# A change to a kernel

A Trainium2 kernel in Tile for eight cores. Each change is traced through the code before it is run; then its result is given, and at the end why.

## The inputs

From the reference program:

~~~python
D_MODEL = 1024
BATCH = 1
SEQ = 1024
DEPTH = 1
GRID_W = 64
CTX_LEN = 256
CHUNK = 128
Q_BLOCK = 128
EPS = 1e-6
ROPE_THETA = 10000.0
N_MOD = 6
A_HEADS = 4
A_HEAD_DIM = 64
A_WIDTH = A_HEADS * A_HEAD_DIM
ATT_Q_HEADS = 8
ATT_KV_HEADS = 2
ATT_HEAD_DIM = 64
ATT_REP = ATT_Q_HEADS // ATT_KV_HEADS
ATT_WIDTH = ATT_Q_HEADS * ATT_HEAD_DIM
ATT_KV_WIDTH = ATT_KV_HEADS * ATT_HEAD_DIM
ATT_SCALE = ATT_HEAD_DIM ** -0.5
ROPE_AXIS_DIM = ATT_HEAD_DIM // 2
ROPE_AXIS_FREQS = ROPE_AXIS_DIM // 2
C_WIDTH = 256
D_MIX = A_WIDTH + ATT_WIDTH + C_WIDTH
D_FF = 2816
OFF_AU = 0
OFF_AV = OFF_AU + A_WIDTH
OFF_Q = OFF_AV + A_WIDTH
OFF_K = OFF_Q + ATT_WIDTH
OFF_V = OFF_K + ATT_KV_WIDTH
OFF_CB = OFF_V + ATT_KV_WIDTH
OFF_CC = OFF_CB + C_WIDTH
OFF_CH = OFF_CC + C_WIDTH
D_IN = OFF_CH + C_WIDTH
kernel_name = "hybrid_parallel_heads_diffusion_trunk"
_first_inputs = setup_float32
~~~

The reference program's inputs, by name, type and shape, before any split over the cores:

~~~text
x: bfloat16 [1, 1024, 1024]
c: bfloat16 [1, 1024]
ctx: bfloat16 [1, 256, 1024]
c_ctx: bfloat16 [1024]
w_mod: bfloat16 [1, 1024, 6144]
b_mod: bfloat16 [1, 6144]
norm1_g: bfloat16 [1, 1024]
w_in: bfloat16 [1, 1024, 2048]
q_norm_g: bfloat16 [1, 64]
k_norm_g: bfloat16 [1, 64]
gmlp_w: bfloat16 [1, 4, 128, 128]
gmlp_b: bfloat16 [1, 4, 128]
conv_c_w: bfloat16 [1, 3, 256]
w_out: bfloat16 [1, 1024, 1024]
norm2_g: bfloat16 [1, 1024]
ffn_up: bfloat16 [1, 1024, 5632]
ffn_conv_w: bfloat16 [1, 3, 5632]
ffn_down: bfloat16 [1, 2816, 1024]
final_g: bfloat16 [1024]
~~~

## The kernel

This version passes the check below. Parts that the changes do not touch are left out, as marked.

~~~python
import numpy as np
import ml_dtypes
from contextlib import ExitStack
from concourse import mybir, bass
from concourse.libnrt import PhysicalAddress, get_dma_mask_from_physical, logical_to_physical_core_id
BF = mybir.dt.bfloat16
F32 = mybir.dt.float32
ALU = mybir.AluOpType
AF = mybir.ActivationFunctionType
AX = mybir.AxisListType
PSUM = bass.MemoryType.PSUM
G8 = [list(range(8))]
EPS = 1e-6
DEPTH = 3
def input_shard_spec():
    return {}
def _tables():
    t = np.arange(1024)
    row, col = (t // 64).astype(np.float64), (t % 64).astype(np.float64)
    inv = 10000.0 ** (-2.0 * np.arange(16) / 32.0)
    ang = np.stack([row[:, None] * inv, col[:, None] * inv], axis=1)
    c, s = np.cos(ang), np.sin(ang)
    cf = np.stack([c, c], axis=2).reshape(1024, 64)
    sf = np.stack([-s, s], axis=2).reshape(1024, 64)
    return np.concatenate([cf, sf], axis=1).astype(np.float32)
def _masks():
    m = np.zeros((8, 18), np.float32)
    for r in range(8):
        if r > 0:
            m[r, r - 1] = 1.0
            m[r, 16] = 1.0
        if r < 7:
            m[r, 8 + r + 1] = 1.0
            m[r, 17] = 1.0
    return m
def kernel(tc, ins, outs):
# ... lines 37 to 57 left out
    SYNC = mybir.DependencyInfo(mybir.DependencyClass.Sync, mybir.DependencyReason.DATA)
    def after(a, b):
        tc.add_manual_dep(a.ins, b.ins.name, SYNC, reason="order")
    es = ExitStack()
    with es:
        es.enter_context(tc.manual_schedule())
        wp = es.enter_context(tc.sbuf_pool(name="wp", bufs=1))
        cp = es.enter_context(tc.sbuf_pool(name="cp", bufs=1))
        er_cm = tc.sbuf_pool(name="er", bufs=1)
        er = er_cm.__enter__()
        ps1 = tc.tile_pool(name="ps1", bufs=1, space=PSUM)
        p1 = ps1.__enter__()
        win = wp.tile([128, 8, 2048], BF, name="win", offset=0)
        wm1 = wp.tile([128, 8, 256], BF, name="wm1", offset=32768)
        wm2 = wp.tile([128, 8, 512], BF, name="wm2", offset=36864)
        wout = wp.tile([128, 8, 1024], BF, name="wout", offset=45056)
        cx = [wp.tile([128, 1024], BF, name=f"cx{t}", offset=135168 + 2048 * t) for t in range(2)]
        cv = er.tile([128, 2, 8], BF, name="cv")
        xt = cp.tile([128, 1024], BF, name="xt")
        ident = cp.tile([128, 128], BF, name="ident")
        stream = []
        def wload(dst, src, hold=None):
            d = sp.dma_start(dst, src)
            if len(stream) >= DEPTH:
                after(d, stream[-DEPTH])
            if hold is not None:
                after(d, hold)
            stream.append(d)
# ... lines 86 to 89 left out
        r1 = er.tile([10, 128], BF, name="r1")
# ... lines 91 to 97 left out
        qg = cp.tile([128, 2, 64], BF, name="qg")
        pool.dma_start(qg[:, 0, :], ins["q_norm_g"][0:1, :].partition_broadcast(128))
        pool.dma_start(qg[:, 1, :], ins["k_norm_g"][0:1, :].partition_broadcast(128))
        rope = er.tile([128, 128], F32, name="rope")
        pool.dma_start(rope[:], rope_d[bass.ds(pid * 128, 128), :])
        mk = cp.tile([128, 18], F32, name="mk")
        pool.dma_start(mk[:], mask_d[bass.ds(pid, 1), :].partition_broadcast(128))
        r2 = er.tile([18, 128], BF, name="r2")
# ... lines 106 to 108 left out
        ones = cp.tile([128, 128], BF, name="ones")
        dve.memset(ones[:], 1.0)
        wz = cp.tile([128, 512], BF, name="wz")
        dve.memset(wz[:], 0.0)
        epsb = cp.tile([128, 1], F32, name="epsb")
        dve.memset(epsb[:], EPS)
        one = cp.tile([128, 1], F32, name="one")
        dve.memset(one[:], 1.0)
        wps = p1.tile([128, 512], F32, name="wps")
        def warm(n, dst=None):
            for _ in range(n):
                pe.matmul(wps[:] if dst is None else dst, lhsT=ones[:], rhs=wz[:], start=True, stop=True)
        def rsq(dst, src):
            act.activation(dst, src, AF.Ln, bias=epsb[0:src.shape[0], :])
            return act.activation(dst, dst, AF.Exp, scale=-0.5)
        th = er.tile([128, 2, 8], F32, name="th")
        dve.tensor_scalar(th[:], cv[:], -1.0, 80.0, ALU.mult, ALU.min)
        ssq = cp.tile([128, 4], F32, name="ssq")
        rs = cp.tile([128, 4], F32, name="rs")
        junk = cp.tile([128, 1024], BF, name="junk")
        sc = cp.tile([128, 2, 8], BF, name="sc")
# ... lines 130 to 138 left out
        r1t = cp.tile([128, 10], F32, name="r1t")
        g1n, bm1 = r1t[:, 0:8], r1t[:, 8:10]
        xn = wp.tile([128, 1024], BF, name="xn", offset=129536)
        cxn = [wp.tile([128, 1024], BF, name=f"cxn{t}", offset=139264 + 2048 * t) for t in range(2)]
        hT = er.tile([128, 8, 130], BF, name="hT")
        hcT = wp.tile([128, 8, 256], BF, name="hcT", offset=147456)
        xT = cp.tile([128, 8, 128], BF, name="xT")
        xnT = er.tile([128, 8, 128], BF, name="xnT")
        cxT = wp.tile([128, 8, 256], BF, name="cxT", offset=143360)
        def trans8(src, dsts, engs):
            for half in range(2):
                tp = p1.tile([128, 4, 128], BF, name="tp", tag="tp", bufs=4)
                for k in range(4):
                    kk = half * 4 + k
                    pe.transpose(tp[:, k, :], src[:, kk * 128:(kk + 1) * 128], ident[:])
                (act.copy if engs[half] else dve.tensor_copy)(dsts(half), tp[:])
        dve.tensor_scalar(cxn[0][:], cx[0][:], rs[:, 2:3], None, ALU.mult)
        xni = dve.tensor_scalar(xn[:], xt[:], rs[:, 0:1], None, ALU.mult)
        r1p = p1.tile([128, 10], BF, name="r1p", tag="tp", bufs=4)
        pe.transpose(r1p[:], r1[:], ident[0:10, 0:10])
        dve.tensor_copy(r1t[:], r1p[:])
        gm = p1.tile([128, 2, 2], F32, name="gm", tag="pj", bufs=3)
# ... lines 161 to 163 left out
        m1 = cp.tile([128, 2, 2], F32, name="m1")
        M1 = cp.tile([128, 8, 2, 2], F32, name="M1")
        m1i = dve.tensor_tensor(m1[:], gm[:], bm1.unsqueeze(2).to_broadcast([128, 2, 2]), ALU.add)
        with tc.collective(replica_groups=G8, shared_outs=[M1[:]], sems=1) as cc:
            inc = cc.remote_dma_broadcast_einops(M1[:], m1[:], remote_sem=cc.sems[0], repeat="R p t v -> S p R t v")
            cc.wait_inc(cc.sems[0], inc, acquire=[M1[:]])
        win_q = win[:, :, 512:1024]
        wload(cx[1][:], ctx_d[128:256, :], hold=m1i)
        for k in range(2):
            wload(win[:, k * 4:k * 4 + 4, 512:1024], win_v[:, k * 4:k * 4 + 4, 512:1024])
        r3 = er.tile([44, 3, 128], BF, name="r3")
        pool.dma_start(r3[:], f_cw.rearrange("w (t p) -> t w p", p=128))
        gw = er.tile([128, 4, 128], BF, name="gw")
        pool.dma_start(gw[:], ins["gmlp_w"][0].rearrange("h p q -> p h q"))
        rc = er.tile([128, 2, 2, 64], F32, name="rc")
        for i in (1, 0):
            s_ = 0.125 if i == 0 else 1.0
            dve.scalar_tensor_tensor(rc[:, i, 0, :], rope[:, 0:64], s_, qg[:, i, :], ALU.mult, ALU.mult)
            gsw = qg[:, i, :].rearrange("p (a h f) -> p a h f", a=2, h=2)
            osw = rc[:, i, 1, :].rearrange("p (a h f) -> p a h f", a=2, h=2)
            rsw = rope[:, 64:128].rearrange("p (a h f) -> p a h f", a=2, h=2)
            for hh in range(2):
                dve.scalar_tensor_tensor(osw[:, :, hh, :], rsw[:, :, hh, :], s_, gsw[:, :, 1 - hh, :], ALU.mult, ALU.mult)
        trans8(xn, lambda h: xnT[:, h * 4:h * 4 + 4, :], (0, 0))
        trans8(cxn[0], lambda h: cxT[:, h * 4:h * 4 + 4, 0:128], (1, 1))
        trans8(xt, lambda h: xT[:, h * 4:h * 4 + 4, :], (1, 0))
        warm(3)
        M1v = M1[:].rearrange("p r t v -> p (r t) v")
        A1 = cp.tile([128, 8, 2], F32, name="A1")
        dve.scalar_tensor_tensor(A1[:], M1v[:, 8:16, :], 1.0, g1n.unsqueeze(2).to_broadcast([128, 8, 2]), ALU.add, ALU.mult)
        def modul(dst, src, k, v, on_act):
            if on_act:
                act.activation(dst, src, AF.Identity, scale=A1[:, k, v:v + 1], bias=M1v[:, k, v:v + 1])
            else:
                dve.tensor_scalar(dst, src, A1[:, k, v:v + 1], M1v[:, k, v:v + 1], ALU.mult, ALU.add)
        for k in range(8):
            modul(hT[:, k, 1:129], xnT[:, k, :], k, 0, k % 3 == 1)
        act.activation(junk[:], cx[1][:], AF.Square, scale=1.0 / 32, accum_out=ssq[:, 3:4])
        kv = p1.tile([128, 256], F32, name="kv", tag="pj", bufs=3)
        for k in range(8):
            pe.matmul(kv[:], lhsT=hT[:, k, 1:129], rhs=win[:, k, 1024:1280], start=(k == 0), stop=(k == 7))
        kvs = cp.tile([128, 272], BF, name="kvs")
        KV = cp.tile([128, 8, 272], BF, name="KV")
        for e in range(2):
            pool.tensor_copy(kvs[:, 256 + 8 * e:264 + 8 * e], hT[:, :, 1 + 127 * e])
        def rope_pre(e, dst, src, b_, nh, i):
            av_ = dst.rearrange("p (h d) -> p h d", d=64)
            s3 = src.rearrange("p (h d) -> p h d", d=64)
            e.tensor_tensor(av_, s3, rc[:, i, 0, :].unsqueeze(1).to_broadcast([128, nh, 64]), ALU.mult)
            s5 = src.rearrange("p (h a t f) -> p h a t f", a=2, t=2, f=16)
            b5 = b_.rearrange("p (h a t f) -> p h a t f", a=2, t=2, f=16)
            r4 = rc[:, i, 1, :].rearrange("p (a t f) -> p a t f", a=2, t=2)
            for t in range(2):
                e.tensor_tensor(b5[:, :, :, t, :], s5[:, :, :, 1 - t, :],
                                r4[:, :, t, :].unsqueeze(1).to_broadcast([128, nh, 2, 16]), ALU.mult)
            return e.tensor_tensor(dst, dst, b_, ALU.add)
        s1 = er.tile([128, 16], F32, name="s1")
        kvf = er.tile([128, 256], F32, name="kvf")
        act.copy(kvf[:], kv[:])
        for g in range(2):
            act.activation(junk[:, g * 64:g * 64 + 64], kvf[:, g * 64:g * 64 + 64], AF.Square, scale=0.125, accum_out=s1[:, 12 + g:13 + g])
        pool.tensor_copy(kvs[:, 128:256], kvf[:, 128:256])
        kn = er.tile([128, 128], F32, name="kn")
        kr = er.tile([128, 128], BF, name="kr")
        rb = er.tile([128, 512], F32, name="rb")
        rope_pre(dve, kn[:], kvf[:, 0:128], rb[:, 0:128], 2, 1)
        rsq(s1[:, 12:14], s1[:, 12:14])
        rsq(rs[:, 3:4], ssq[:, 3:4])
        dve.tensor_tensor(kr[:].rearrange("p (h d) -> p h d", d=64), kn[:].rearrange("p (h d) -> p h d", d=64),
                          s1[:, 12:14].unsqueeze(2).to_broadcast([128, 2, 64]), ALU.mult)
        dve.tensor_scalar(cxn[1][:], cx[1][:], rs[:, 3:4], None, ALU.mult)
        warm(3)
        tk = p1.tile([128, 128], BF, name="tk", tag="tp", bufs=4)
        pe.transpose(tk[:], kr[:], ident[:])
        kvi = dve.tensor_copy(kvs[:, 0:128], tk[:])
        with tc.collective(replica_groups=G8, shared_outs=[KV[:]], sems=1) as cc:
            inc = cc.remote_dma_broadcast_einops(KV[:], kvs[:], remote_sem=cc.sems[0], repeat="R p f -> S p R f")
            cc.wait_inc(cc.sems[0], inc, acquire=[KV[:]])
        gbr = cp.tile([4, 128], BF, name="gbr")
        pool.dma_start(gbr[:], ins["gmlp_b"][0])
        selt = cp.tile([4, 2, 128], BF, name="selt")
        pool.dma_start(selt[:], sel_d[:, :, :])
        for c in (256, 0, 1280, 1536, 1792):
            wload(win[:, :, c:c + 256], win_v[:, :, c:c + 256], hold=kvi if c == 256 else None)
        wm2_v = w_mod[:, bass.ds(pid * 512 + 2048, 512)].rearrange("(p j) n -> p j n", p=128)
        for h in range(2):
            wload(wm2[:, h * 4:h * 4 + 4, :], wm2_v[:, h * 4:h * 4 + 4, :])
        wout_v = w_out.rearrange("(k p) n -> p k n", p=128)
        for h in range(4):
# ... lines 253 to 256 left out
        def load_up(i, hold=None):
            t = wp.tile([128, 8, 2, 256], BF, name=f"wup{i}", offset=45056 + 16384 + i * 8192)
            for a in range(2):
                wload(t[:, :, a, :], up_v[:, :, a, i * 256:(i + 1) * 256], hold=hold if a == 0 else None)
            wup.append(t)
        def load_dn(i):
            t = wp.tile([128, 2, 1024], BF, name=f"wdn{i}", offset=i * 4096)
            wload(t[:], dn_v[:, 2 * i:2 * i + 2, :])
            wdn.append(t)
        qf = er.tile([128, 512], F32, name="qf")
        qn = wp.tile([128, 512], F32, name="qn", offset=133120)
        qr = er.tile([128, 512], BF, name="qr")
        sq = er.tile([128, 512], F32, name="sq")
        trans8(cxn[1], lambda h: cxT[:, h * 4:h * 4 + 4, 128:256], (1, 1))
        qp = p1.tile([128, 512], F32, name="qp", tag="pj", bufs=3)
        for k in range(8):
            pe.matmul(qp[:].rearrange("p (j g d) -> p j g d", g=2, d=64), lhsT=hT[:, k, 1:129],
                      rhs=win_q[:, k, :].rearrange("p (g j d) -> p j g d", g=2, d=64), start=(k == 0), stop=(k == 7))
        for k in range(8):
            modul(hcT[:, k, :], cxT[:, k, :], k, 1, k in (1, 4))
        kvc = []
        for t in range(2):
            kvc.append(p1.tile([128, 256], F32, name=f"kvc{t}", tag="pj", bufs=3))
            for k in range(8):
                pe.matmul(kvc[t][:], lhsT=hcT[:, k, t * 128:(t + 1) * 128], rhs=win[:, k, 1024:1280], start=(k == 0), stop=(k == 7))
        for h in range(2):
            act.copy(qf[:, h * 256:h * 256 + 256], qp[:, h * 256:h * 256 + 256])
        act.activation(sq[:], qf[:], AF.Square, scale=0.125)
        kcf = er.tile([128, 2, 256], F32, name="kcf")
        for t in range(2):
            act.copy(kcf[:, t, :], kvc[t][:])
        rope_pre(pool, qn[:, 256:512], qf[:, 256:512], rb[:, 256:512], 4, 0)
        rope_pre(dve, qn[:, 0:256], qf[:, 0:256], rb[:, 0:256], 4, 0)
        QT = [cp.tile([128, 2, 128], BF, name=f"QT{i}") for i in range(2)]
        def q_norm(e, h):
            e.tensor_tensor(qr[:, h * 256:h * 256 + 256].rearrange("p (h d) -> p h d", d=64),
                            qn[:, h * 256:h * 256 + 256].rearrange("p (h d) -> p h d", d=64),
                            s1[:, h * 4:h * 4 + 4].unsqueeze(2).to_broadcast([128, 4, 64]), ALU.mult)
        def q_trans(h, tq):
            for j in range(2):
                pe.transpose(tq[:, j, :], qr[:, h * 256 + j * 128:h * 256 + j * 128 + 128], ident[:])
            dve.tensor_copy(QT[h][:], tq)
        KcT = cp.tile([128, 256], BF, name="KcT")
        Vc = cp.tile([128, 2, 128], BF, name="Vc")
        kcb = er.tile([128, 2, 2, 64], BF, name="kcb")
        mixT = cp.tile([128, 8, 128], BF, name="mixT")
        wsT = cp.tile([128, 4, 128], BF, name="wsT")
        tw = p1.tile([128, 4, 128], BF, name="tw", tag="tp", bufs=4)
        for h in range(4):
            pe.transpose(tw[:, h, :], gw[:, h, :], ident[:])
        r2p = p1.tile([128, 18], BF, name="r2p", tag="tp", bufs=4)
        pe.transpose(r2p[:], r2[:], ident[0:18, 0:18])
        r3p = p1.tile([128, 3, 44], BF, name="r3p", tag="tp", bufs=4)
        for w in range(3):
            pe.transpose(r3p[:, w, :], r3[:, w, :], ident[0:44, 0:44])
        sqc = er.tile([128, 2, 128], F32, name="sqc")
        act.activation(sqc[:], kcf[:, :, 0:128], AF.Square, scale=0.125)
        dve.tensor_reduce(s1[:, 8:12], sqc[:].rearrange("p t (h d) -> p (t h) d", d=64), AX.X, ALU.add)
        dve.tensor_reduce(s1[:, 0:8], sq[:].rearrange("p (h d) -> p h d", d=64), AX.X, ALU.add)
        rsq(s1[:, 0:12], s1[:, 0:12])
        q_norm(dve, 0)
        q_norm(pool, 1)
        q_trans(0, p1.tile([128, 2, 128], BF, name="tq", tag="tp", bufs=4)[:])
        for t in range(2):
            for g in range(2):
                dve.scalar_tensor_tensor(kcb[:, t, g, :], kcf[:, t, g * 64:g * 64 + 64], s1[:, 8 + 2 * t + g:9 + 2 * t + g],
                                         qg[:, 1, :], ALU.mult, ALU.mult)
        pool.tensor_copy(Vc[:], kcf[:, :, 128:256])
        tk2 = p1.tile([128, 2, 128], BF, name="tk2", tag="tp", bufs=4)
        for t in range(2):
            pe.transpose(tk2[:, t, :], kcb[:, t, :, :], ident[:])
        dve.tensor_copy(KcT[:], tk2[:].rearrange("p t n -> p (t n)"))
        r2t = cp.tile([128, 18], F32, name="r2t")
        act.copy(r2t[:], r2p[:])
        bm2, g2n = r2t[:, 0:4], r2t[:, 4:12]
        ccw = r2t[:, 12:18].rearrange("p (w t) -> p w t", w=3)
        fcwf = cp.tile([128, 3, 44], F32, name="fcwf")
        act.copy(fcwf[:], r3p[:])
        act.copy(wsT[:], tw[:])
        def halo(dst, src, tmp, red):
            for s in range(2):
                dve.tensor_tensor(tmp[:, s, :, :], src(s), mk[:, s * 8:(s + 1) * 8].unsqueeze(1).to_broadcast([128, 8, 8]), ALU.mult)
            dve.tensor_reduce(red, tmp, AX.X, ALU.add)
            dve.tensor_copy(dst[:, :, 0], red[:, 0, :])
            dve.tensor_copy(dst[:, :, 129], red[:, 1, :])
        ht_ = cp.tile([128, 2, 8, 8], F32, name="ht_")
        hr_ = cp.tile([128, 2, 8], F32, name="hr_")
        def projT(dsts, c0, n):
            for t in range(2):
                for k in range(8):
                    pe.matmul(dsts[t], lhsT=win[:, k, c0 + t * 128:c0 + (t + 1) * 128],
                              rhs=hT[:, k, 0:130] if n == 130 else hT[:, k, 1:129], start=(k == 0), stop=(k == 7))
        m2 = cp.tile([128, 4], F32, name="m2")
        M2 = cp.tile([128, 8, 4], F32, name="M2")
        M2v = M2[:].rearrange("p r t -> p (r t)")
        G1 = M2v[:, 0:8]
        B2 = M2v[:, 8:16]
        A2 = cp.tile([128, 8], F32, name="A2")
# ... lines 355 to 358 left out
        ps2 = tc.tile_pool(name="ps2", bufs=1, space=PSUM, reuse_waits="tile")
        p2 = ps2.__enter__()
        SS = [p2.tile([128, 1536], F32, name=f"S{i}", offset=6144 * i) for i in range(2)]
        TT = [p2.tile([128, 512], F32, name=f"T{i}", offset=12288 + 2048 * i) for i in range(2)]
        Sb = [SS[i][:, 0:1280] for i in range(2)]
        pt0 = TT[0][:, 0:256].bitcast(BF).rearrange("p (t n) -> p t n", n=128)
        pt1 = TT[1][:, 0:384].bitcast(BF).rearrange("p (t n) -> p t n", n=128)
        Oa = TT[0][:, 256:512].rearrange("p (j g d) -> p j g d", g=2, d=64)
        Oc = TT[1][:, 384:512].rearrange("p (g d) -> p g d", g=2)
        Op = [Oa[:, 0, :, :], Oa[:, 1, :, :], Oc, Oa[:, 0, :, :]]
        Pb = [wp.tile([128, 1280], BF, name=f"P{i}", offset=126976 + i * 2560) for i in range(2)]
        PTb = [wp.tile([128, 10, 128], BF, name=f"PT{i}", offset=135168 + i * 2560) for i in range(2)]
        sums = cp.tile([128, 8], F32, name="sums")
        nmx = cp.tile([128, 8], F32, name="nmx")
        rin = cp.tile([128, 8], F32, name="rin")
        Ob = cp.tile([128, 8, 64], BF, name="Ob")
        def scores(n):
            j, g = n // 2, n % 2
            pr = slice(g * 64, g * 64 + 64)
            S = Sb[n % 2]
            q_ = QT[j // 2][pr, j % 2, :]
            for r in range(2):
                pe.matmul(S[:, r * 512:(r + 1) * 512], lhsT=q_, rhs=KV[pr, r * 4:(r + 1) * 4, 0:128], start=True, stop=True)
            pe.matmul(S[:, 1024:1280], lhsT=q_, rhs=KcT[pr, :], start=True, stop=True)
        def rowmax(n):
            dve.tensor_reduce(nmx[:, n:n + 1], Sb[n % 2], AX.X, ALU.max, negate=True)
        def expo(n):
            act.activation(Pb[n % 2][:], Sb[n % 2], AF.Exp, bias=nmx[:, n:n + 1], accum_out=sums[:, n:n + 1])
        def transp(n):
            for t in range(10):
                pe.transpose(pt0[:, t, :] if t < 4 else pt1[:, t - 4, :], Pb[n % 2][:, t * 128:(t + 1) * 128], ident[:])
        def evac_a(n):
            act.copy(PTb[n % 2][:, 0:4, :], pt0)
        def evac_d(n):
            dve.tensor_copy(PTb[n % 2][:, 4:10, :], pt1)
        def pv(n):
            g = n % 2
            for t in range(10):
                rhs = KV[:, t, 128 + g * 64:192 + g * 64] if t < 8 else Vc[:, t - 8, g * 64:g * 64 + 64]
                pe.matmul(Op[n // 2][:, g, :], lhsT=PTb[n % 2][:, t, :], rhs=rhs, start=(t == 0), stop=(t == 9))
        Obv = Ob[:].rearrange("p (g j) d -> p j g d", g=2)
        def normo(j):
            dve.reciprocal(rin[:, 2 * j:2 * j + 2], sums[:, 2 * j:2 * j + 2])
            dve.tensor_tensor(Obv[:, j, :, :], Op[j], rin[:, 2 * j:2 * j + 2].unsqueeze(2).to_broadcast([128, 2, 64]), ALU.mult)
        mo = [None] * 8
        def mo_part(f, ks, first, last):
            for i, k in enumerate(ks):
                pe.matmul(mo[f][:, 0:128], lhsT=wout[:, k, f * 128:(f + 1) * 128], rhs=mixT[:, k, :],
                          start=(first and i == 0), stop=(last and i == len(ks) - 1))
        def o_trans(dst, hs):
            for i, t in enumerate(hs):
                pe.transpose(dst[:, i, :], Ob[:, 2 * t:2 * t + 2, :], ident[:])
        gx = er.tile([128, 512], F32, name="gx")
        gq = er.tile([128, 512], F32, name="gq")
        gg = er.tile([128, 512], F32, name="gg")
        ug = gg[:, 256:512].rearrange("p (t n) -> p t n", t=2)
        vg = gg[:, 0:256].rearrange("p (h d) -> p h d", d=64)
        mu = cp.tile([128, 4], F32, name="mu")
        var = cp.tile([128, 4], F32, name="var")
        vsq = cp.tile([128, 4, 64], F32, name="vsq")
        vln = cp.tile([128, 4, 64], BF, name="vln")
        zz = cp.tile([128, 2, 130], F32, name="zz")
        ccs = cp.tile([128, 2, 130], F32, name="ccs")
        cbs = cp.tile([128, 2, 128], F32, name="cbs")
        yy = cp.tile([128, 2, 128], F32, name="yy")
        y2 = vsq[:].rearrange("p h d -> p (h d)").rearrange("p (t n) -> p t n", t=2)
        def short_conv():
            for w in range(3):
                dst = yy[:] if w == 0 else y2
                pool.tensor_tensor(dst, zz[:, :, w:w + 128], ccw[:, w, :].unsqueeze(2).to_broadcast([128, 2, 128]), ALU.mult)
                if w:
                    pool.tensor_tensor(yy[:], yy[:], y2, ALU.add)
            pool.tensor_tensor(mixT[:, 6:8, :], cbs[:], yy[:], ALU.mult)
        scores(0)
        rowmax(0)
        scores(1)
        rowmax(1)
        expo(0)
        q_trans(1, SS[1][:, 1408:1536].bitcast(BF).rearrange("p (t n) -> p t n", t=2))
        avu = TT[0][:]
        for k in range(8):
            pe.matmul(avu[:, 0:256], lhsT=hT[:, k, 1:129], rhs=win[:, k, 256:512], start=(k == 0), stop=(k == 7))
        projT([avu[:, 256 + 128 * t:384 + 128 * t] for t in range(2)], 0, 128)
        pcb = TT[1][:, 0:256].rearrange("p (t n) -> p t n", t=2)
        projT([pcb[:, t, :] for t in range(2)], 1280, 128)
        act.copy(gx[:], avu)
        act.activation(gq[:], avu, AF.Square, scale=0.044715 ** 0.5)
        act.copy(cbs[:], pcb)
        halo(hT[:], lambda s: KV[:, :, 264 - 8 * s:272 - 8 * s].rearrange("p r k -> p k r"), ht_[:], hr_[:])
        dve.scalar_tensor_tensor(gq[:], gq[:], 1.0, gx[:], ALU.add, ALU.mult)
        dve.tensor_scalar(gq[:], gq[:], -1.5957691216057308, 43.0, ALU.mult, ALU.min)
        def spare(n, w, o=0):
            return SS[n % 2][:, 1280 + o:1280 + o + w]
        def proj1(dst, c0):
            for k in range(8):
                pe.matmul(dst, lhsT=win[:, k, c0:c0 + 128], rhs=hT[:, k, 0:130], start=(k == 0), stop=(k == 7))
        for n in range(8):
            if n + 2 < 8:
                scores(n + 2)
                if n < 4:
                    proj1(spare(n, 130), (1536, 1792)[n % 2] + 128 * (n // 2))
            if n == 2:
                gm2 = spare(0, 4, 132)
                for t in range(4):
                    for j in range(8):
                        pe.matmul(gm2[:, t:t + 1], lhsT=wm2[:, j, t * 128:(t + 1) * 128], rhs=sc[:, 0, j:j + 1], start=(j == 0), stop=(j == 7))
            if n > 0:
                pv(n - 1)
            transp(n)
# ... lines 468 to 470 left out
                rowmax(n + 2)
            evac_a(n)
            evac_d(n)
            if n in (0, 2):
                act.copy(ccs[:, n // 2, :], spare(n, 130))
            if n in (1, 3):
                dve.tensor_tensor(zz[:, n // 2, :], spare(n, 130), ccs[:, n // 2, :], ALU.mult)
            if n == 0:
                act.activation(gq[:], gq[:], AF.Exp)
            if n == 1:
                act.activation(gq[:], gq[:], AF.Ln, bias=one[:])
                act.activation(gq[:], gq[:], AF.Exp, scale=-1.0)
                pool.tensor_tensor(gg[:], gq[:], gx[:], ALU.mult)
            if n == 2:
                dve.tensor_tensor(m2[:], gm2, bm2, ALU.add)
                with tc.collective(replica_groups=G8, shared_outs=[M2[:]], sems=1) as cc:
                    inc = cc.remote_dma_broadcast_einops(M2[:], m2[:], remote_sem=cc.sems[0], repeat="R p t -> S p R t")
                    cc.wait_inc(cc.sems[0], inc, acquire=[M2[:]])
                dve.tensor_reduce(mu[:], vg, AX.X, ALU.add)
                dve.tensor_scalar(mu[:], mu[:], 1.0 / 64, None, ALU.mult)
                pool.tensor_tensor(vg, vg, mu[:].unsqueeze(2).to_broadcast([128, 4, 64]), ALU.subtract)
                pool.tensor_tensor(vsq[:], vg, vg, ALU.mult)
            if n == 3:
                normo(0)
                dve.tensor_reduce(var[:], vsq[:], AX.X, ALU.add)
                dve.tensor_scalar(var[:], var[:], 1.0 / 64, None, ALU.mult)
                rsq(var[:], var[:])
                pool.tensor_tensor(vln[:], vg, var[:].unsqueeze(2).to_broadcast([128, 4, 64]), ALU.mult)
                short_conv()
            if n == 5:
                normo(1)
            if n == 6:
                b2 = p2.tile([128, 512], F32, name="b2", offset=4096)
                to = b2[:, 0:128].bitcast(BF).rearrange("p (t n) -> p t n", t=2)
# ... lines 505 to 509 left out
                    pe.matmul(mx[:, t, :], lhsT=selt[:, t, :], rhs=gbr[:], start=False, stop=True)
                dve.tensor_copy(mixT[:, 2:5:2, :], to)
                dve.tensor_tensor(mixT[:, 0:2, :], mx, ug, ALU.mult)
                normo(2)
        for f in (0, 1, 3, 4, 5):
            mo[f] = p2.tile([128, 512], F32, name=f"mo{f}", offset=2048 * f)
            mo_part(f, (6, 7, 0, 1, 2, 4), True, False)
            if f == 1:
                pv(7)
        normo(3)
        mo[2] = p2.tile([128, 512], F32, name="mo2", offset=4096)
        to2 = TT[1][:, 0:128].bitcast(BF).rearrange("p (t n) -> p t n", t=2)
        o_trans(to2, (1, 3))
        mo_part(2, (6, 7, 0, 1, 2, 4), True, False)
        mo[6], mo[7] = mo[0], mo[1]
        dve.tensor_copy(mixT[:, 3:6:2, :], to2)
        dve.scalar_tensor_tensor(A2[:], M2v[:, 16:24], 1.0, g2n, ALU.add, ALU.mult)
        er_cm.__exit__(None, None, None)
        wk = es.enter_context(tc.sbuf_pool(name="wk", bufs=2, reuse_waits="tile"))
        lt = es.enter_context(tc.sbuf_pool(name="lt", bufs=1, reuse_waits="tile"))
        x1T = lt.tile([128, 8, 128], F32, name="x1T")
        x1b = lt.tile([128, 8, 128], BF, name="x1b")
        sq2 = junk[:].rearrange("p (f n) -> p f n", f=8)
        u2 = lt.tile([128, 8, 128], F32, name="u2")
        msq = TT[0][:, 0:128]
# ... lines 535 to 543 left out
        h2T = lt.tile([128, 8, 130], BF, name="h2T")
        hb = lt.tile([128, 2, 8], BF, name="hb")
        hf = lt.tile([128, 2, 8], F32, name="hf")
        HB = lt.tile([128, 8, 2, 8], BF, name="HB")
# ... lines 548 to 551 left out
        with tc.collective(replica_groups=G8, shared_outs=[HB[:]], sems=1) as cc:
            inc = cc.remote_dma_broadcast_einops(HB[:], hb[:], remote_sem=cc.sems[0], repeat="R p e k -> S p R e k")
            cc.wait_inc(cc.sems[0], inc, acquire=[HB[:]])
        for k in range(8):
            dve.scalar_tensor_tensor(u2[:, k, :], x1T[:, k, :], A2[:, k:k + 1], rr, ALU.mult, ALU.mult)
# ... lines 557 to 561 left out
        g2r = lt.tile([128, 8, 128], BF, name="g2r")
        pool.tensor_copy(g2r[:], M2v[:, 24:32].unsqueeze(2).to_broadcast([128, 8, 128]))
        fg = lt.tile([128, 1024], BF, name="fg")
# ... lines 565 to 567 left out
        ps4 = tc.tile_pool(name="ps4", bufs=1, space=PSUM, reuse_waits="tile")
        p4 = ps4.__enter__()
        us = [p4.tile([128, 130], F32, name=f"u{i}", offset=2048 * i) for i in range(6)]
        dn = [p4.tile([128, 512], F32, name=f"dn{i}", offset=12288 + 2048 * i) for i in range(2)]
        gts = [None] * 22
        YOn = [wp.tile([128, 1024], BF, name=f"YOn{r}", offset=45056 + 2048 * r) for r in range(1, 4)]
        YOb = [wp.tile([128, 4, 512], BF, name=f"YOb{i}", offset=45056 + 8192 + 4096 * i) for i in range(2)]
# ... lines 575 to 577 left out
        x1 = lt.tile([128, 1024], BF, name="x1")
        g2b = lt.tile([128, 1024], F32, name="g2b")
        def down(i):
            for n in range(2):
                pe.matmul(dn[n][:], lhsT=gts[i][:], rhs=wdn[i // 2][:, i % 2, n * 512:(n + 1) * 512], start=(i == 0), stop=(i == 21))
        def up(i, a, cols):
            wt = wup[i // 2]
            c0 = (i % 2) * 128
            for k in range(8):
                pe.matmul(us[(2 * i + a) % 6][:, cols], lhsT=wt[:, k, a, c0:c0 + 128], rhs=h2T[:, k, cols], start=(k == 0), stop=(k == 7))
        def conv(i, a):
            u_ = us[(2 * i + a) % 6]
            ti = a * 22 + i
            t1 = wk.tile([128, 128], F32, name="t1", tag=f"t1{a}", bufs=2)
            act.activation(t1[:], u_[:, 1:129], AF.Copy, scale=fcwf[:, 1, ti:ti + 1])
            t2 = wk.tile([128, 128], F32, name="t2", tag=f"t2{a}", bufs=2)
            dve.scalar_tensor_tensor(t2[:], u_[:, 0:128], fcwf[:, 0, ti:ti + 1], t1[:], ALU.mult, ALU.add)
            t3 = wk.tile([128, 128], F32, name="t3", tag=f"t3{a}", bufs=2)
            dve.scalar_tensor_tensor(t3[:], u_[:, 2:130], fcwf[:, 2, ti:ti + 1], t2[:], ALU.mult, ALU.add)
            return t3
        def fin(i, cvd):
            sg = wk.tile([128, 128], F32, name="sg", tag="sg", bufs=2)
            act.activation(sg[:], cvd[1][:], AF.Silu)
            gt = wk.tile([128, 128], BF, name="gt", tag="gt", bufs=5)
            pool.tensor_tensor(gt[:], sg[:], cvd[0][:], ALU.mult)
            gts[i] = gt
        def g2_half(half, bank):
            gp = dn[bank][:].rearrange("p (t n) -> p t n", n=128)
            for t in range(4):
                pe.matmul(gp[:, t, :], lhsT=g2r[:, half * 4 + t, :], rhs=ident[:], start=True, stop=True)
            act.copy(g2b[:, half * 512:(half + 1) * 512], dn[bank][:])
# ... lines 609 to 651 left out
        x2 = wp.tile([128, 1024], F32, name="x2", offset=61440)
        xg = wp.tile([128, 1024], F32, name="xg", offset=61440 + 4096)
        fs = cp.tile([128, 4], F32, name="fs")
# ... lines 655 to 659 left out
        fr = lt.tile([128, 1], F32, name="fr")
# ... lines 661 to 666 left out
        yo = wp.tile([128, 1024], BF, name="yo", offset=61440 + 8192)
# ... lines 668 to 672 left out
        with tc.collective(replica_groups=G8, shared_outs=[t[:] for t in YOn + YOb], sems=5) as cc:
            for arm in tc.SwitchCoreId([mybir.EngineType.Pool], n=256):
                rank = arm.logical % 8
                def phys(r):
                    return logical_to_physical_core_id(arm.logical - rank + r, arm.node_id_4, trn_type="TRN2")
# ... lines 678 to 680 left out
                if rank == 0:
                    cc.wait_entry_barrier(synchronizes=[t[:] for t in YOn + YOb])
                    n = [get_dma_mask_from_physical(phys(r), dst).bit_count() for r in range(8)]
                    for r in range(1, 4):
                        cc.wait_inc(cc.sems[r - 1], n[r], acquire=[YOn[r - 1][:]])
                    for i in range(2):
                        cc.wait_inc(cc.sems[3 + i], sum(n[4:]), acquire=[YOb[i][:]])
                elif rank < 4:
                    cc.remote_dma(YOn[rank - 1][:], yo[:], remote_sem=cc.sems[rank - 1], **to_root)
# ... lines 690 to 697 left out
~~~

## The check

Each version is built for the chip and then run in the instruction-level simulator with its race detector on. The run must end, and the outputs must be finite and agree with the reference within bounds. A version can fail by a data race, a semaphore race, a deadlock, NaN or inf, wrong values, a read of memory that it has not written, or a refusal by the build. The simulator fills memory that was never written with NaN and refuses most reads of bytes that still belong to an earlier tile. Tile gives a tile its slot at its first write; tiles of one tag take their slots in the order in which the code first writes them, while other ready work may be reordered; a deadlock over slots is found when the kernel is built.

## Change 1, to the kernel above

~~~diff
--- before.py
+++ after.py
@@ -186,7 +186,6 @@
                 dve.scalar_tensor_tensor(osw[:, :, hh, :], rsw[:, :, hh, :], s_, gsw[:, :, 1 - hh, :], ALU.mult, ALU.mult)
         trans8(xn, lambda h: xnT[:, h * 4:h * 4 + 4, :], (0, 0))
         trans8(cxn[0], lambda h: cxT[:, h * 4:h * 4 + 4, 0:128], (1, 1))
-        trans8(xt, lambda h: xT[:, h * 4:h * 4 + 4, :], (1, 0))
         warm(3)
         M1v = M1[:].rearrange("p r t v -> p (r t) v")
         A1 = cp.tile([128, 8, 2], F32, name="A1")
@@ -198,7 +197,6 @@
                 dve.tensor_scalar(dst, src, A1[:, k, v:v + 1], M1v[:, k, v:v + 1], ALU.mult, ALU.add)
         for k in range(8):
             modul(hT[:, k, 1:129], xnT[:, k, :], k, 0, k % 3 == 1)
-        act.activation(junk[:], cx[1][:], AF.Square, scale=1.0 / 32, accum_out=ssq[:, 3:4])
         kv = p1.tile([128, 256], F32, name="kv", tag="pj", bufs=3)
         for k in range(8):
             pe.matmul(kv[:], lhsT=hT[:, k, 1:129], rhs=win[:, k, 1024:1280], start=(k == 0), stop=(k == 7))
@@ -228,11 +226,12 @@
         rb = er.tile([128, 512], F32, name="rb")
         rope_pre(dve, kn[:], kvf[:, 0:128], rb[:, 0:128], 2, 1)
         rsq(s1[:, 12:14], s1[:, 12:14])
+        act.activation(junk[:], cx[1][:], AF.Square, scale=1.0 / 32, accum_out=ssq[:, 3:4])
         rsq(rs[:, 3:4], ssq[:, 3:4])
         dve.tensor_tensor(kr[:].rearrange("p (h d) -> p h d", d=64), kn[:].rearrange("p (h d) -> p h d", d=64),
                           s1[:, 12:14].unsqueeze(2).to_broadcast([128, 2, 64]), ALU.mult)
         dve.tensor_scalar(cxn[1][:], cx[1][:], rs[:, 3:4], None, ALU.mult)
-        warm(3)
+        trans8(xt, lambda h: xT[:, h * 4:h * 4 + 4, :], (0, 0))
         tk = p1.tile([128, 128], BF, name="tk", tag="tp", bufs=4)
         pe.transpose(tk[:], kr[:], ident[:])
         kvi = dve.tensor_copy(kvs[:, 0:128], tk[:])
@@ -263,6 +262,14 @@
             t = wp.tile([128, 2, 1024], BF, name=f"wdn{i}", offset=i * 4096)
             wload(t[:], dn_v[:, 2 * i:2 * i + 2, :])
             wdn.append(t)
+        def halo(dst, src, tmp, red):
+            for s in range(2):
+                dve.tensor_tensor(tmp[:, s, :, :], src(s), mk[:, s * 8:(s + 1) * 8].unsqueeze(1).to_broadcast([128, 8, 8]), ALU.mult)
+            dve.tensor_reduce(red, tmp, AX.X, ALU.add)
+            dve.tensor_copy(dst[:, :, 0], red[:, 0, :])
+            dve.tensor_copy(dst[:, :, 129], red[:, 1, :])
+        ht_ = cp.tile([128, 2, 8, 8], F32, name="ht_")
+        hr_ = cp.tile([128, 2, 8], F32, name="hr_")
         qf = er.tile([128, 512], F32, name="qf")
         qn = wp.tile([128, 512], F32, name="qn", offset=133120)
         qr = er.tile([128, 512], BF, name="qr")
@@ -292,10 +299,11 @@
             e.tensor_tensor(qr[:, h * 256:h * 256 + 256].rearrange("p (h d) -> p h d", d=64),
                             qn[:, h * 256:h * 256 + 256].rearrange("p (h d) -> p h d", d=64),
                             s1[:, h * 4:h * 4 + 4].unsqueeze(2).to_broadcast([128, 4, 64]), ALU.mult)
-        def q_trans(h, tq):
+        def q_trans(h):
+            tq = p1.tile([128, 2, 128], BF, name="tq", tag="tp", bufs=4)
             for j in range(2):
                 pe.transpose(tq[:, j, :], qr[:, h * 256 + j * 128:h * 256 + j * 128 + 128], ident[:])
-            dve.tensor_copy(QT[h][:], tq)
+            return tq
         KcT = cp.tile([128, 256], BF, name="KcT")
         Vc = cp.tile([128, 2, 128], BF, name="Vc")
         kcb = er.tile([128, 2, 2, 64], BF, name="kcb")
@@ -309,14 +317,30 @@
         r3p = p1.tile([128, 3, 44], BF, name="r3p", tag="tp", bufs=4)
         for w in range(3):
             pe.transpose(r3p[:, w, :], r3[:, w, :], ident[0:44, 0:44])
+        def projT(dsts, c0, n):
+            for t in range(2):
+                for k in range(8):
+                    pe.matmul(dsts[t], lhsT=win[:, k, c0 + t * 128:c0 + (t + 1) * 128],
+                              rhs=hT[:, k, 0:130] if n == 130 else hT[:, k, 1:129], start=(k == 0), stop=(k == 7))
+        gx = er.tile([128, 512], F32, name="gx")
+        gq = er.tile([128, 512], F32, name="gq")
+        gg = er.tile([128, 512], F32, name="gg")
+        avu = p1.tile([128, 512], F32, name="avu", tag="pj", bufs=3)
+        for k in range(8):
+            pe.matmul(avu[:, 0:256], lhsT=hT[:, k, 1:129], rhs=win[:, k, 256:512], start=(k == 0), stop=(k == 7))
+        projT([avu[:, 256 + 128 * t:384 + 128 * t] for t in range(2)], 0, 128)
         sqc = er.tile([128, 2, 128], F32, name="sqc")
         act.activation(sqc[:], kcf[:, :, 0:128], AF.Square, scale=0.125)
         dve.tensor_reduce(s1[:, 8:12], sqc[:].rearrange("p t (h d) -> p (t h) d", d=64), AX.X, ALU.add)
         dve.tensor_reduce(s1[:, 0:8], sq[:].rearrange("p (h d) -> p h d", d=64), AX.X, ALU.add)
         rsq(s1[:, 0:12], s1[:, 0:12])
+        act.copy(gx[:], avu[:])
+        act.activation(gq[:], avu[:], AF.Square, scale=0.044715 ** 0.5)
+        halo(hT[:], lambda s: KV[:, :, 264 - 8 * s:272 - 8 * s].rearrange("p r k -> p k r"), ht_[:], hr_[:])
         q_norm(dve, 0)
         q_norm(pool, 1)
-        q_trans(0, p1.tile([128, 2, 128], BF, name="tq", tag="tp", bufs=4)[:])
+        dve.tensor_copy(QT[0][:], q_trans(0)[:])
+        tq1 = q_trans(1)
         for t in range(2):
             for g in range(2):
                 dve.scalar_tensor_tensor(kcb[:, t, g, :], kcf[:, t, g * 64:g * 64 + 64], s1[:, 8 + 2 * t + g:9 + 2 * t + g],
@@ -326,6 +350,13 @@
         for t in range(2):
             pe.transpose(tk2[:, t, :], kcb[:, t, :, :], ident[:])
         dve.tensor_copy(KcT[:], tk2[:].rearrange("p t n -> p (t n)"))
+        dve.tensor_copy(QT[1][:], tq1[:])
+        dve.scalar_tensor_tensor(gq[:], gq[:], 1.0, gx[:], ALU.add, ALU.mult)
+        dve.tensor_scalar(gq[:], gq[:], -1.5957691216057308, 43.0, ALU.mult, ALU.min)
+        act.activation(gq[:], gq[:], AF.Exp)
+        act.activation(gq[:], gq[:], AF.Ln, bias=one[:])
+        act.activation(gq[:], gq[:], AF.Exp, scale=-1.0)
+        pool.tensor_tensor(gg[:], gq[:], gx[:], ALU.mult)
         r2t = cp.tile([128, 18], F32, name="r2t")
         act.copy(r2t[:], r2p[:])
         bm2, g2n = r2t[:, 0:4], r2t[:, 4:12]
@@ -333,19 +364,6 @@
         fcwf = cp.tile([128, 3, 44], F32, name="fcwf")
         act.copy(fcwf[:], r3p[:])
         act.copy(wsT[:], tw[:])
-        def halo(dst, src, tmp, red):
-            for s in range(2):
-                dve.tensor_tensor(tmp[:, s, :, :], src(s), mk[:, s * 8:(s + 1) * 8].unsqueeze(1).to_broadcast([128, 8, 8]), ALU.mult)
-            dve.tensor_reduce(red, tmp, AX.X, ALU.add)
-            dve.tensor_copy(dst[:, :, 0], red[:, 0, :])
-            dve.tensor_copy(dst[:, :, 129], red[:, 1, :])
-        ht_ = cp.tile([128, 2, 8, 8], F32, name="ht_")
-        hr_ = cp.tile([128, 2, 8], F32, name="hr_")
-        def projT(dsts, c0, n):
-            for t in range(2):
-                for k in range(8):
-                    pe.matmul(dsts[t], lhsT=win[:, k, c0 + t * 128:c0 + (t + 1) * 128],
-                              rhs=hT[:, k, 0:130] if n == 130 else hT[:, k, 1:129], start=(k == 0), stop=(k == 7))
         m2 = cp.tile([128, 4], F32, name="m2")
         M2 = cp.tile([128, 8, 4], F32, name="M2")
         M2v = M2[:].rearrange("p r t -> p (r t)")
@@ -364,8 +382,7 @@
         pt0 = TT[0][:, 0:256].bitcast(BF).rearrange("p (t n) -> p t n", n=128)
         pt1 = TT[1][:, 0:384].bitcast(BF).rearrange("p (t n) -> p t n", n=128)
         Oa = TT[0][:, 256:512].rearrange("p (j g d) -> p j g d", g=2, d=64)
-        Oc = TT[1][:, 384:512].rearrange("p (g d) -> p g d", g=2)
-        Op = [Oa[:, 0, :, :], Oa[:, 1, :, :], Oc, Oa[:, 0, :, :]]
+        Op = [Oa[:, j % 2, :, :] for j in range(4)]
         Pb = [wp.tile([128, 1280], BF, name=f"P{i}", offset=126976 + i * 2560) for i in range(2)]
         PTb = [wp.tile([128, 10, 128], BF, name=f"PT{i}", offset=135168 + i * 2560) for i in range(2)]
         sums = cp.tile([128, 8], F32, name="sums")
@@ -398,8 +415,8 @@
                 pe.matmul(Op[n // 2][:, g, :], lhsT=PTb[n % 2][:, t, :], rhs=rhs, start=(t == 0), stop=(t == 9))
         Obv = Ob[:].rearrange("p (g j) d -> p j g d", g=2)
         def normo(j):
-            dve.reciprocal(rin[:, 2 * j:2 * j + 2], sums[:, 2 * j:2 * j + 2])
-            dve.tensor_tensor(Obv[:, j, :, :], Op[j], rin[:, 2 * j:2 * j + 2].unsqueeze(2).to_broadcast([128, 2, 64]), ALU.mult)
+            dve.reciprocal(rin[:, 2 * j:2 * j + 4], sums[:, 2 * j:2 * j + 4])
+            dve.tensor_tensor(Obv[:, j:j + 2, :, :], Oa, rin[:, 2 * j:2 * j + 4].rearrange("p (j g) -> p j g", g=2).unsqueeze(3).to_broadcast([128, 2, 2, 64]), ALU.mult)
         mo = [None] * 8
         def mo_part(f, ks, first, last):
             for i, k in enumerate(ks):
@@ -408,9 +425,6 @@
         def o_trans(dst, hs):
             for i, t in enumerate(hs):
                 pe.transpose(dst[:, i, :], Ob[:, 2 * t:2 * t + 2, :], ident[:])
-        gx = er.tile([128, 512], F32, name="gx")
-        gq = er.tile([128, 512], F32, name="gq")
-        gg = er.tile([128, 512], F32, name="gg")
         ug = gg[:, 256:512].rearrange("p (t n) -> p t n", t=2)
         vg = gg[:, 0:256].rearrange("p (h d) -> p h d", d=64)
         mu = cp.tile([128, 4], F32, name="mu")
@@ -434,34 +448,27 @@
         scores(1)
         rowmax(1)
         expo(0)
-        q_trans(1, SS[1][:, 1408:1536].bitcast(BF).rearrange("p (t n) -> p t n", t=2))
-        avu = TT[0][:]
-        for k in range(8):
-            pe.matmul(avu[:, 0:256], lhsT=hT[:, k, 1:129], rhs=win[:, k, 256:512], start=(k == 0), stop=(k == 7))
-        projT([avu[:, 256 + 128 * t:384 + 128 * t] for t in range(2)], 0, 128)
+        pcc = TT[0][:, 0:260].rearrange("p (t n) -> p t n", t=2)
+        pch = [TT[0][:, 260:390], TT[1][:, 256:386]]
         pcb = TT[1][:, 0:256].rearrange("p (t n) -> p t n", t=2)
+        gm2 = TT[1][:, 388:392]
         projT([pcb[:, t, :] for t in range(2)], 1280, 128)
-        act.copy(gx[:], avu)
-        act.activation(gq[:], avu, AF.Square, scale=0.044715 ** 0.5)
+        projT([pcc[:, t, :] for t in range(2)], 1536, 130)
+        projT(pch, 1792, 130)
+        for t in range(4):
+            for j in range(8):
+                pe.matmul(gm2[:, t:t + 1], lhsT=wm2[:, j, t * 128:(t + 1) * 128], rhs=sc[:, 0, j:j + 1], start=(j == 0), stop=(j == 7))
         act.copy(cbs[:], pcb)
-        halo(hT[:], lambda s: KV[:, :, 264 - 8 * s:272 - 8 * s].rearrange("p r k -> p k r"), ht_[:], hr_[:])
-        dve.scalar_tensor_tensor(gq[:], gq[:], 1.0, gx[:], ALU.add, ALU.mult)
-        dve.tensor_scalar(gq[:], gq[:], -1.5957691216057308, 43.0, ALU.mult, ALU.min)
-        def spare(n, w, o=0):
-            return SS[n % 2][:, 1280 + o:1280 + o + w]
-        def proj1(dst, c0):
-            for k in range(8):
-                pe.matmul(dst, lhsT=win[:, k, c0:c0 + 128], rhs=hT[:, k, 0:130], start=(k == 0), stop=(k == 7))
+        act.copy(ccs[:], pcc)
+        for t in range(2):
+            dve.tensor_tensor(zz[:, t, :], pch[t], ccs[:, t, :], ALU.mult)
+        dve.tensor_tensor(m2[:], gm2, bm2, ALU.add)
+        with tc.collective(replica_groups=G8, shared_outs=[M2[:]], sems=1) as cc:
+            inc = cc.remote_dma_broadcast_einops(M2[:], m2[:], remote_sem=cc.sems[0], repeat="R p t -> S p R t")
+            cc.wait_inc(cc.sems[0], inc, acquire=[M2[:]])
         for n in range(8):
             if n + 2 < 8:
                 scores(n + 2)
-                if n < 4:
-                    proj1(spare(n, 130), (1536, 1792)[n % 2] + 128 * (n // 2))
-            if n == 2:
-                gm2 = spare(0, 4, 132)
-                for t in range(4):
-                    for j in range(8):
-                        pe.matmul(gm2[:, t:t + 1], lhsT=wm2[:, j, t * 128:(t + 1) * 128], rhs=sc[:, 0, j:j + 1], start=(j == 0), stop=(j == 7))
             if n > 0:
                 pv(n - 1)
             transp(n)
@@ -471,34 +478,19 @@
                 rowmax(n + 2)
             evac_a(n)
             evac_d(n)
-            if n in (0, 2):
-                act.copy(ccs[:, n // 2, :], spare(n, 130))
-            if n in (1, 3):
-                dve.tensor_tensor(zz[:, n // 2, :], spare(n, 130), ccs[:, n // 2, :], ALU.mult)
-            if n == 0:
-                act.activation(gq[:], gq[:], AF.Exp)
             if n == 1:
-                act.activation(gq[:], gq[:], AF.Ln, bias=one[:])
-                act.activation(gq[:], gq[:], AF.Exp, scale=-1.0)
-                pool.tensor_tensor(gg[:], gq[:], gx[:], ALU.mult)
-            if n == 2:
-                dve.tensor_tensor(m2[:], gm2, bm2, ALU.add)
-                with tc.collective(replica_groups=G8, shared_outs=[M2[:]], sems=1) as cc:
-                    inc = cc.remote_dma_broadcast_einops(M2[:], m2[:], remote_sem=cc.sems[0], repeat="R p t -> S p R t")
-                    cc.wait_inc(cc.sems[0], inc, acquire=[M2[:]])
                 dve.tensor_reduce(mu[:], vg, AX.X, ALU.add)
                 dve.tensor_scalar(mu[:], mu[:], 1.0 / 64, None, ALU.mult)
                 pool.tensor_tensor(vg, vg, mu[:].unsqueeze(2).to_broadcast([128, 4, 64]), ALU.subtract)
                 pool.tensor_tensor(vsq[:], vg, vg, ALU.mult)
             if n == 3:
-                normo(0)
                 dve.tensor_reduce(var[:], vsq[:], AX.X, ALU.add)
                 dve.tensor_scalar(var[:], var[:], 1.0 / 64, None, ALU.mult)
                 rsq(var[:], var[:])
                 pool.tensor_tensor(vln[:], vg, var[:].unsqueeze(2).to_broadcast([128, 4, 64]), ALU.mult)
                 short_conv()
-            if n == 5:
-                normo(1)
+            if n == 4:
+                normo(0)
             if n == 6:
                 b2 = p2.tile([128, 512], F32, name="b2", offset=4096)
                 to = b2[:, 0:128].bitcast(BF).rearrange("p (t n) -> p t n", t=2)
@@ -510,13 +502,12 @@
                     pe.matmul(mx[:, t, :], lhsT=selt[:, t, :], rhs=gbr[:], start=False, stop=True)
                 dve.tensor_copy(mixT[:, 2:5:2, :], to)
                 dve.tensor_tensor(mixT[:, 0:2, :], mx, ug, ALU.mult)
-                normo(2)
         for f in (0, 1, 3, 4, 5):
             mo[f] = p2.tile([128, 512], F32, name=f"mo{f}", offset=2048 * f)
             mo_part(f, (6, 7, 0, 1, 2, 4), True, False)
             if f == 1:
                 pv(7)
-        normo(3)
+        normo(2)
         mo[2] = p2.tile([128, 512], F32, name="mo2", offset=4096)
         to2 = TT[1][:, 0:128].bitcast(BF).rearrange("p (t n) -> p t n", t=2)
         o_trans(to2, (1, 3))
~~~

### Trace

1. Hunks in order.
- `trans8(xt)` leaves the first group of transposes, and the `Square` of `cx[1]` leaves the place before `kv`.
- The `Square` lands before `rsq(rs[:, 3:4])`; `trans8(xt, ..., (0, 0))` replaces `warm(3)` (tag `tp`, two tiles, both evacuated on DVE).
- `halo`, `ht_` and `hr_` move up.
- `q_trans` allocates its own `tq` (tag `tp`, bufs 4) and returns it uncopied.
- `avu` becomes a `pj` tile; `gx`, `gq`, `gg` and `projT` move up; `halo` is called before `q_norm`.
- `tq1 = q_trans(1)` precedes `tk2`; the `QT[1]` copy follows the `KcT` copy; the whole `gq` chain precedes the `r2t`, `fcwf` and `wsT` copies.
- `Op` uses `Oa[:, j % 2]`; `normo` handles two pairs.
- `pcc`, `pch`, `gm2` use TT[0]/TT[1] ahead of the loop; the M2 collective moves there; the loop loses its spare columns.
- `normo` calls become `normo(0)` at n == 4 and `normo(2)` after `pv(7)`.

2. Moved `Square`. It writes `junk` and `ssq[:, 3:4]`, read by `rsq(rs[:, 3:4], ssq[:, 3:4])` on the next line, and `rs[:, 3:4]` then feeds `cxn[1]`. The earlier `junk` writes at columns 0:128 are on the same engine and nobody reads them. Writer precedes reader under the same names.

3. Moved `trans8(xt)`. Two `tp` tiles, each evacuated by `dve.tensor_copy` before DVE reaches the `kvs[:, 0:128]` copy. `tk` is the third. Each evacuation depends only on its own transposes, and DVE has no earlier line waiting on `tk`. The tag drains here.

4. `pj`, 3 slots: `gm`, `kv`, `qp`, `kvc0`, `kvc1`, `avu`. In turn that is slots 0, 1, 2, 0, 1, 2. `avu` needs `qp` gone; its readers are the two `act.copy(qf...)` lines, written earlier and dependent only on `qp`. `avu` is 512 fp32 = 2048 bytes, one bank; its three groups run one after another, so a later `start` clears bits of finished data only. `wps` 1 + `tp` 4 + `pj` 3 = 8 banks, unchanged.

5. `tp`, 4 slots, at the changed site. Live tiles in order of first write:
- `tw`: four transposes; its only printed reader is `act.copy(wsT[:], tw[:])`.
- `r2p`: reader `act.copy(r2t[:], r2p[:])`.
- `r3p`: reader `act.copy(fcwf[:], r3p[:])`.
- `tq` for h=0: reader `dve.tensor_copy(QT[0][:], ...)`.
- `tq` for h=1: reader `dve.tensor_copy(QT[1][:], tq1[:])`.
- `tk2`: reader `dve.tensor_copy(KcT[:], ...)`.
Before the change the list was `tw, r2p, r3p, tq, tk2`: `tq` was copied inside `q_trans`, so `tk2` had its slot, and the three ACT copies had nothing from DVE after `KcT` ahead of them.

6. Question: where does `tk2` get a slot now? The first three hold three slots and `tq0` the fourth. `tq1` can take `tq0`'s slot after the `QT[0]` copy, which DVE reaches. Now `tw, r2p, r3p, tq1` fill all four. `tk2` needs one of four releases:
- `tq1`: released by the `QT[1]` copy. On DVE it is written after `dve.tensor_copy(KcT[:], tk2...)`, which needs `tk2` written.
- `r2p`, `r3p`, `tw`: released by ACT copies. On ACT they are written after `act.activation(gq[:], gq[:], AF.Exp)`. That reads `gq` from `dve.tensor_scalar(gq[:], ..., 43.0, ...)`, which on DVE follows the `QT[1]` copy and so the `KcT` copy.
Every release therefore sits behind the `KcT` copy, and the `KcT` copy sits behind `tk2`'s transposes.

7. Question: would a fixed rotation of slots escape? Whatever the start slot k, `tw`=k, `r2p`=k+1, `r3p`=k+2, `tq0`=k+3, `tq1`=k. Then `tq1` waits on the `wsT` copy, which waits on the `gq` Exp, on DVE work after `KcT`, on `tk2`, which PE issues after `tq1`. The cycle is the same one step earlier.

8. Question: may an engine take the `QT[1]` copy, or the `r2t` copy, ahead of its written place? Both are ready as data. The body is under `es.enter_context(tc.manual_schedule())`, with named engines, so the written order on each engine is taken as kept. The Trainium skill (PSUM page) gives ScalarE and VectorE strict FIFO queues, so the hardware will not lift the copy past a waiting `KcT`. If the builder did reorder ready work here, the cycle would vanish; this is the remaining doubt.

9. `halo` on DVE before `q_norm`. It reads `KV`, acquired by `cc.wait_inc` above, and `mk`. The send of `kvs` depends on `kvi`, earlier on DVE. It writes `hT` columns 0 and 129, read only by the 130-wide `projT` calls later. No cross-core cycle shows.

10. TT packing. `pcc` columns 0:260 and `pch[0]` 260:390 in one 512-column bank; `pcb` 0:256, `pch[1]` 256:386, `gm2` 388:392 in the other. Columns are disjoint and each accumulation group is consecutive on PE. `zz` takes one PSUM input (`pch[t]`) and one SBUF input (`ccs`), legal for VectorE. Weights match: 1536 gives `ccs`, 1792 gives the factor of `zz`, as the spare version did for t = 0 and 1.

11. `normo`. At n=4 `pv(3)` has completed pairs 0 and 1, with `sums[:, 0:4]`; `Oa` is [128, 2, 2, 64], matching `Obv[:, 0:2]`. `pv(4)` at n=5 rewrites `Oa[:, 0]` after that read is written. `Ob` index is g*4+j, so pairs 0 and 1 are heads 0, 1, 4, 5. The end call `normo(2)` uses `rin[:, 4:8]` and fills heads 2, 3, 6, 7, which `o_trans(to2, (1, 3))` reads. The n == 6 transposes stand in left-out lines.

12. Weighing. Data flow, banks and shapes hold at the printed places. The `tp` tag has five tiles whose lives must overlap in four slots, with every release queued behind the blocked reader, under either free-slot or rotating allocation. It does not depend on timing and is met when slots are assigned. The forecast is a deadlock found at build; the doubt is only whether ready copies may be moved ahead.

Verdict before the run: it deadlocks (chance of passing: 10 in 100).

### Result

The version deadlocked.

~~~text
concourse.bass_interp.DeadlockException: Deadlock detected!
Tile tk2_473 (needed by I-474, InstMatmult from kernel.py::351) is waiting for a slot of tag 'tp' of pool 'ps1' (bufs=4); all of that tag's slots are held by r2p_412, r3p_414, tq_465, tw_407.
Tile wdn0_496 (needed by I-497, InstDMACopy from kernel.py::80) is waiting for a slot of tag 'offset=0 bytes=4096 bufs=1 align_bytes=32' of pool 'wp' (bufs=1); live tiles on the bytes of that tag's free slots: win_115.
If the tiles on a line above must be live at the same time, raise bufs= for their tag or give some of them another tag.
If tiles on the same bytes must be live at the same time, give one of them other bytes, for example with offset= or a larger ring window.
Core 0, ins I-475, InstMatmult from kernel.py::351 deadlocked waiting for instruction I-474, InstMatmult from kernel.py::351 to start in instruction I-475
Core 0, ins I-476, InstTensorCopy from kernel.py::352 deadlocked waiting for instruction I-475, InstMatmult from kernel.py::351 to complete in instruction I-476
Core 0, ins I-476, InstTensorCopy from kernel.py::352 deadlocked waiting for instruction I-474, InstMatmult from kernel.py::351 to complete in instruction I-476
Core 0, ins I-477, InstTensorCopy from kernel.py::353 deadlocked waiting for instruction I-476, InstTensorCopy from kernel.py::352 to start in instruction I-477
Core 0, ins I-478, InstTensorScalarPtr from kernel.py::354 deadlocked waiting for instruction I-477, InstTensorCopy from kernel.py::353 to start in instruction I-478
Core 0, ins I-479, InstTensorScalarPtr from kernel.py::355 deadlocked waiting for instruction I-478, InstTensorScalarPtr from kernel.py::354 to complete in instruction I-479
Core 0, ins I-480, InstActivation from kernel.py::356 deadlocked waiting for instruction I-479, InstTensorScalarPtr from kernel.py::355 to complete in instruction I-480
[cut]
~~~

## Trying a fix

Step 6 found this: `tk2_473` needs one of the slots held by `r2p_412`, `r3p_414`, `tq_465` and `tw_407`, and I-476, I-477 and I-480 wait in turn. A repair must free one slot independently of `KcT`; hoisting the `wsT` copy keeps the new DVE order.

~~~diff
--- before.py
+++ after.py
@@ -354,4 +354,5 @@
         dve.scalar_tensor_tensor(gq[:], gq[:], 1.0, gx[:], ALU.add, ALU.mult)
         dve.tensor_scalar(gq[:], gq[:], -1.5957691216057308, 43.0, ALU.mult, ALU.min)
+        act.copy(wsT[:], tw[:])
         act.activation(gq[:], gq[:], AF.Exp)
         act.activation(gq[:], gq[:], AF.Ln, bias=one[:])
@@ -364,5 +365,4 @@
         fcwf = cp.tile([128, 3, 44], F32, name="fcwf")
         act.copy(fcwf[:], r3p[:])
-        act.copy(wsT[:], tw[:])
         m2 = cp.tile([128, 4], F32, name="m2")
         M2 = cp.tile([128, 8, 4], F32, name="M2")
~~~

ACT reaches the `wsT` copy before the Exp that waits on DVE. The copy needs only the four transposes into `tw`, earlier on PE, so its slot goes to `tk2`. The `wdn0` line should clear once the later reads of `win` run. No tile or byte is added. The remaining risk is a second fault hidden behind this deadlock, in the early M2 collective, the TT packing or left-out lines. Chance of passing: 82 in 100.

The patched version passed the check.

The pass confirms that one release ahead of the `Exp` on ACT frees `tk2`, and that the early M2 collective and the TT packing pass as well; the patched version was not run on a chip. The patch cures the fault. It gives up only the place of the `wsT` copy, so the `gq` chain now queues behind it on ACT. By the code, writing the `QT[1]` copy before the `KcT` copy would also free a slot. The "must" before the patch is too strict: with `tk2`'s transposes written before `q_trans(1)`, `tk2` could take the slot that the `QT[0]` copy already frees, with no further release.

## Why change 1 failed

The rule that decides is that a tile's first write waits for a free slot of its tag; it stands in the message. That each engine keeps its written order comes from the code under `tc.manual_schedule()`, and the messages agree for DVE: I-477 and I-478 each wait for the instruction before them to start. Before the change only the `tq` for h=0 had tag `tp`, the other lying in `SS[1]`, and `q_trans` copied it at once, so `tk2` could take its slot. The `gq` chain then ran on ACT after the copies.

On a chip. The build stops while the instructions are being ordered, so no program exists and nothing reaches a chip.

The trace in hindsight. The forecast was right, and step 6 decided it. The result settles step 8's doubt: the ready `QT[1]` copy was not moved ahead of the `KcT` copy. It also chooses between steps 6 and 7: `tk2`, not the second `tq`, is the tile that waits, so the free-slot account of step 6 is what happened and step 7's rotation is not. Step 4's claim that `avu` needs `qp` gone rests on the same rotation. With free slots any one of the three `pj` releases would do, and its conclusion that `avu` gets a slot stands. The pass of the patched version bears out the conclusions of steps 9 to 11 for the check, though step 11's use of `Ob` at n == 6 rested partly on left-out lines.

To carry over. When a change adds a tile to a tag, delays the last use of one of its tiles or puts more work ahead of that use on an in-order queue, list the tiles of that tag live at the next first write. If they fill the tag's slots, check that at least one release does not wait, directly or through other work, on the new tile.
